# A change to a kernel

A Trainium2 kernel in raw Bass. Each change is traced through the code before it is run; then its result is given, and at the end why.

## The inputs

From the reference program:

~~~python
D_MODEL = 2048
BATCH = 1
SEQ = 256
DEPTH = 2
DEC_BATCH = 8
DEC_SEQ = 8
PAST_LEN = 2048
PAGE_SIZE = 128
N_META = 16
N_EVEN = (DEPTH + 1) // 2
N_ODD = DEPTH // 2
D_A = D_MODEL // 2
H_A = 8
BS_A = D_A // H_A
CONV_A = 4
C_RG = 8.0
D_B = D_MODEL // 2
H_B = 8
DK_B = D_B // H_B
DV_B = D_B // H_B
CHUNK_B = 64
LB_FLOOR = 1e-30
D_C = D_MODEL // 2
GROUP_C = 16
G_C = D_C // GROUP_C
P_C = 64
D_FF = ((8 * D_MODEL // 3 + 127) // 128) * 128
CONV_F = 3
EPS = 1e-6
EVEN_SPLITS = (D_A, D_A, D_B, D_B, D_B, D_B)
EVEN_SPLIT_IDX = tuple(int(v) for v in np.cumsum(EVEN_SPLITS)[:-1])
kernel_name = "hybrid_rglru_hgrn2_s5_convffn_step"
F32 = jnp.float32
~~~

The reference program's inputs, by name, type and shape:

~~~text
x_prompt: float32 [1, 256, 2048]
x_sample: float32 [8, 8, 2048]
state_a_conv: float32 [1, 8, 3, 1024]
state_a_h: float32 [1, 8, 1024]
state_b_S: float32 [1, 8, 8, 128, 128]
state_c_re: float32 [1, 8, 64, 64]
state_c_im: float32 [1, 8, 64, 64]
state_ffn_conv: float32 [2, 8, 2, 5504]
meta_tokens: float32 [16, 2048]
g_mix: float32 [2, 2048]
w_in_e: float32 [1, 2048, 6144]
conv_a_w: float32 [1, 4, 1024]
conv_a_b: float32 [1, 1024]
w_ra: float32 [1, 8, 128, 128]
b_ra: float32 [1, 8, 128]
w_ia: float32 [1, 8, 128, 128]
b_ia: float32 [1, 8, 128]
lam_a: float32 [1, 1024]
lb_logits: float32 [1, 1024]
gn_b: float32 [1, 1024]
w_out_e: float32 [1, 2048, 2048]
w_in_c: float32 [1, 2048, 1024]
lam_re: float32 [1, 64, 64]
lam_im: float32 [1, 64, 64]
log_dt: float32 [1, 64]
bmat_re: float32 [1, 64, 64, 16]
bmat_im: float32 [1, 64, 64, 16]
cmat_re: float32 [1, 64, 16, 64]
cmat_im: float32 [1, 64, 16, 64]
d_skip: float32 [1, 1024]
w_glu_v: float32 [1, 1024, 2048]
w_glu_g: float32 [1, 1024, 2048]
g_ffn: float32 [2, 2048]
w_up: float32 [2, 2048, 5504]
w_gate: float32 [2, 2048, 5504]
conv_f_w: float32 [2, 3, 5504]
conv_f_b: float32 [2, 5504]
w_down: float32 [2, 5504, 2048]
g_final: float32 [2048]
~~~

## The kernel

This version passes the check below. Parts that the changes do not touch are left out, as marked.

~~~python
import numpy as np
import concourse.bass as bass
from concourse import mybir
from contextlib import ExitStack
F32 = mybir.dt.float32
F32R = mybir.dt.float32r
U32 = mybir.dt.uint32
ALU = mybir.AluOpType
ACT = mybir.ActivationFunctionType
ds = bass.ds
P = 128
D = 2048
DC = D // P
META, SEQ = 16, 256
TP = META + SEQ
NS, LS = 8, 8
T = TP + NS * LS
DA = D // 2
HEADS = DA // P
FFC = 43
DFF = FFC * P
EPS = 1e-6
# ... lines 23 to 26 left out
PARTS = [(0, 15), (15, 14), (29, 14)]
G5, C5, P5 = 64, 16, 64
PAIRS = G5 // 2
CH = 16
POOL_PAIRS = 8
DVE_PAIRS = PAIRS - POOL_PAIRS
DEAD = META - 2
NCH = T // CH
PCH = TP // CH
LEVELS = (0, 1, 2, 4, 8, 16, 32, 64, 128, 256)
NLV = len(LEVELS)
LVR, LVT = 16, NLV + 1
LV_HALF = {5: 1, 6: 2, 7: 4, 8: 5, 9: 7, 10: 8}
LV_END = {4: 0, 6: 3, 8: 6, 10: 9}
DECAYS = {2: (0, 168), 4: (168, 84), 8: (252, 42), 16: (294, 17), 32: (311, 8), 64: (319, 4), 128: (323, 2)}
POOL_HEAD, DVE_HEAD = 9, 12
# ... lines 43 to 48 stand in the diff
COL = {}
# ... lines 50 to 54 left out
    COL[_name] = _n
# ... lines 56 to 59 left out
        self.eng, self.sem, self.base, self.k, self.i, self.per = eng, sem, 0, 0, None, 0
    def then(self, ins):
        ins.then_inc(self.sem, 1)
        self.k += 1
        if self.i is None:
            self.eng.wait_ge(self.sem, self.base + self.k)
        else:
            self.eng.wait_ge(self.sem, self.i * self.per + (self.base + self.k))
# ... lines 68 to 76 left out
    def enter(self, i, per, first=0):
        self.base += self.k - first * per
        self.k, self.i, self.per = 0, i, per
# ... lines 80 to 85 left out
        self.name, self.bodies, self.tiles, self.groups, self.banks = name, bodies, tiles, groups, banks
        self.tile0, self.group0 = tile0, group0
    def tile(self, i, j):
        return i * self.tiles + (self.tile0 + j)
    def slot_use(self, i, j):
        return i * (self.tiles // RING) + ((self.tile0 + j) // RING + 1)
    def group(self, i, r):
        return i * self.groups + (self.group0 + r)
    def bank(self, r):
        return r % self.banks
# ... lines 96 to 106 left out
def halves(n):
    return [(0, (n + 1) // 2), ((n + 1) // 2, n // 2)]
# ... lines 109 to 118 left out
STORES_A = len(conv_row_parts(216, 24)) + 2
STORES_F = len(conv_row_parts(774, 86))
STORES_C = 4
def build(nc, a, o):
    PH, _ = plan()
    ctx = ExitStack()
    with ctx:
        def sb(name, shape, dt=F32):
            return ctx.enter_context(nc.sbuf_tensor(name, shape, dt))
        def sem(name):
            return ctx.enter_context(nc.semaphore(name))
        X = sb("X", [P, DC, T])
# ... lines 131 to 134 left out
        ident = sb("ident", [P, P])
        ones = sb("ones", [P, P])
        masks = sb("masks", [P, 4])
        rs = sb("rs", [P, T])
# ... lines 139 to 146 left out
        def place(name, shape, at, dt=F32):
# ... lines 148 to 160 left out
        (XA, CT, IG, AA, HH, GA, Q, FZ, V, GB, SB, K, FM, QF, W, OB, TK, TV, TVM, WR, SS, SR, FE, FT, AT, AX, EM, M8) = union(
            at_u, ("XA", [P, 363]), ("CT", [P, 363]), ("IG", [P, T]), ("AA", [P, T]), ("HH", [P, T]), ("GA", [P, T]),
            ("Q", [P, T]), ("FZ", [P, T]), ("V", [P, T]), ("GB", [P, T]), ("SB", [P, T]), ("K", [P, 3 * P]),
            ("FM", [P, T]), ("QF", [P, T]), ("W", [P, T]), ("OB", [P, T]), ("TK", [P, 3, P]), ("TV", [P, 3, P]),
            ("TVM", [P, NS, P]), ("WR", [P, 2, P]), ("SS", [P, NS, P]), ("SR", [P, P]), ("FE", [P, NS]),
            ("FT", [P, 368]), ("AT", [P, T]), ("AX", [P, P + 2 * CH]), ("EM", [P, 339]), ("M8", [P, NS]))
# ... lines 167 to 169 left out
        UP, CV, GT, AC, SF, NCF, srow, orow = union(
            at_u, ("UP", [P, UPW]), ("CV", [P, UPW]), ("GT", [P, T]), ("AC", [P, T]),
            ("SF", [P, NS * 2, FFC]), ("NCF", [P, 1 + NS, 2, FFC]), ("srow", [P, 6, P]), ("orow", [P, 7, P]))
        xs, _ = place("xs", [P, 2, PAIRS, T], 0)
        U5, CTm, BTm, A5, A16, ys5, TT, cm5, m1v, st5, mp5 = union(
            at_u, ("U5", [P, 8, T]), ("CTm", [P, 8, 2, P]), ("BTm", [P, 8, 2, P]), ("A5", [P, 2, 2, PAIRS]),
            ("A16", [P, 2, 2, PAIRS]), ("ys5", [P, 2, T]), ("TT", [P, 3, PAIRS, CH]), ("cm5", [P, 2, 2, PAIRS]),
            ("m1v", [P, 2, DVE_PAIRS * PCH]), ("st5", [P, NS, 2, PAIRS]), ("mp5", [P, 2, 2, 144]))
# ... lines 178 to 180 left out
        fin5, = union(at_m1v, ("fin5", [P, 1 + NS, 2, PAIRS]))
        SC, = union(at_m1v + 4 * 2 * DVE_PAIRS * PCH, ("SC", [P, PCH, 2, PAIRS]))
# ... lines 183 to 190 left out
        wide = [ctx.enter_context(nc.psum_tensor(f"banks{2 * i}", [P, 2, 512], F32)) for i in range(2)]
        bank = [wide[i // 2][:, i % 2, :] for i in range(4)]
        bank += [ctx.enter_context(nc.psum_tensor(f"bank{i}", [P, 512], F32)) for i in range(4, 8)]
# ... lines 194 to 199 stand in the diff
        landed = [sem(f"landed{s}") for s in range(RING)]
# ... lines 201 to 203 left out
        evac = sem("evac")
        h_hi, h_lo = sem("h_hi"), sem("h_lo")
        act_hi, act_lo = sem("act_hi"), sem("act_lo")
# ... lines 207 to 216 left out
        out_dma = sem("out_dma")
# ... lines 218 to 223 left out
        vt, tv_copied, sr_copied = sem("vt"), sem("tv_copied"), sem("sr_copied")
        u_ready, s_done, inter = sem("u_ready"), sem("s_done"), sem("inter")
        sbg, oo, oms, oinv, osq, ob = sem("sbg"), sem("oo"), sem("oms"), sem("oinv"), sem("osq"), sem("ob")
        wr_in, ss_in, s_out = sem("wr_in"), sem("ss_in"), sem("s_out")
        up_in, cv0, cv2, gelu, prod = sem("up_in"), sem("cv0"), sem("cv2"), sem("gelu"), sem("prod")
        sf_in, sf_t, sf_c = sem("sf_in"), sem("sf_t"), sem("sf_c")
        nc_t, nc_c, nc_v = sem("nc_t"), sem("nc_c"), sem("nc_v")
        in5, a5v, a5a, t5, c5, x5, x5a = (sem(n) for n in ("in5", "a5v", "a5a", "t5", "c5", "x5", "x5a"))
        scan5, scan5p, a16, fs_t, fs_c, y5v, y5g = (sem(n) for n in ("scan5", "scan5p", "a16", "fs_t", "fs_c", "y5v", "y5g"))
# ... lines 233 to 236 left out
        def one(t, c):
            return t[:, ds(c, 1), :].rearrange("p a t -> p (a t)")
        def part(t, c, r):
            return t[:, ds(c, 1), r, :].rearrange("p a t -> p (a t)")
        def col(name, k=0):
            return prm[:, COL[name] + k:COL[name] + k + 1]
# ... lines 243 to 248 left out
        def decays(h):
            if h == 1:
                return FM[:, 0:T]
            at, n = DECAYS[h]
# ... lines 253 to 255 left out
        def halves_of(t, h, half):
            return t.rearrange("p (b two w) -> p b two w", two=2, w=h)[:, :, half, :]
        EM_AT = {1: 0, 2: 168, 4: 252, 8: 294, 16: 311, 32: 319, 64: 323}
# ... lines 259 to 269 stand in the diff
                eng.tensor_tensor(m(prod0), A(0), prev, ALU.mult)
# ... lines 271 to 277 stand in the diff
                st.leave(LS - 1)
            with st.eng.Fori(0, CH - 1) as i:
                st.enter(i, 3)
# ... lines 281 to 290 stand in the diff
        @block.sync
        def _(e):
            flat = lambda x: x.rearrange("(c p) -> c p", p=P)
# ... lines 294 to 316 left out
            def load(ph, i, j, w, k0, kn, c):
                e.wait_ge(split, ph.tile(i, j) + 1)
                e.dma_start(raw[:, j % RING, 0:kn * P].rearrange("p (k n) -> p k n", k=kn),
                            w[k0 * P:(k0 + kn) * P, ds(c, P)].rearrange("(k p) n -> p k n", p=P)) \
                    .then_inc(landed[j % RING], 16)
            ph = ph_head = PH["head"]
            columns = [3 * DA, 2 * DA, 4 * DA, 0, 5 * DA, DA]
# ... lines 324 to 330 stand in the diff
                for p, (f0, n) in enumerate(PARTS):
                    with e.Fori(0, n) as i:
                        for j in range(4):
# ... lines 334 to 341 stand in the diff
                    load(PH["win"], i, j, a["w_in_c"][0], 8 * (j % 2), 8, i * (2 * P) + (j // 2) * P)
# ... lines 343 to 347 left out
        def _(e):
            sc = nc.scalar
            def round_tile(ph, i, j):
                e.wait_ge(landed[j % RING], (ph.slot_use(i, j) + 1) * 16)
                e.wait_ge(used, ph.tile(i, j) + 1 + RING)
                sc.activation(wh[:, j % RING, :], raw[:, j % RING, :], ACT.Copy).then_inc(rounded, 1)
            def hi_of_x(ph, i, r, g, c):
                e.wait_ge(evac, ph.group(i, r) + 1 + BANK_CREDIT)
                sc.activation(part(h, c, 0), one(X, c), ACT.Copy, scale=prm[:, ds(c + g, 1)]).then_inc(h_hi, 1)
            def norm_root(n):
                e.wait_ge(ms_inv, n + 1)
                sc.activation(rs[:], rs[:], ACT.Sqrt).then_inc(rstd, 1)
# ... lines 360 to 408 left out
            def end_of(i, j):
                n = i + 1
                if j == 0:
                    e.wait_ge(kt, n)
                    sc.activation(TK[:, 0:2, :], BM[0][:, 0:256].rearrange("p (a n) -> p a n", a=2), ACT.Copy)
                    sc.activation(TK[0:80, 2, :], BM[0][0:80, 256:384], ACT.Copy).then_inc(tk_copied, 1)
                    e.wait_ge(evac, ph.group(i, 5) + 1 + BANK_CREDIT)
                    sc.activation(GA[:], GA[:], ACT.Gelu_apprx_tanh).then_inc(ga, 1)
                if j == 1:
                    e.wait_ge(inter, n + 1)
                    sc.activation(OB[:], BO[:, 0:T], ACT.Copy)
                    sc.activation(W[:], BO[:, 0:T], ACT.Square).then_inc(oo, 1)
                    e.wait_ge(u_ready, n)
                    e.wait_ge(s_out, i * 32 + 16)
                    sc.activation(SR[:], BA[0][:, 0:P], ACT.Copy).then_inc(sr_copied, 1)
                if j == 2:
# ... lines 425 to 446 stand in the diff
                        hi_of_x(ph, i, j // 2, COL["g_ffn"], i * 2 + j // 2)
            def store_rows(src, parts, dst_p, dst_s):
# ... lines 449 to 475 stand in the diff
                                              scale=dcol("conv_f_w", i, (l * 3 + 2) * FFC + f0),
                                              bias=dcol("conv_f_b", i, l * FFC + f0)).then_inc(cv0, 1)
                            if j == 2:
                                e.wait_ge(cv2, i + (cc + 1))
                                sc.activation(CV[:, 0:UPW - 2], CV[:, 0:UPW - 2], ACT.Gelu_apprx_tanh).then_inc(gelu, 1)
# ... lines 481 to 507 stand in the diff
# ... lines 508 to 518 left out
            for k, c in enumerate(YORDER):
# ... lines 520 to 522 left out
                sc.activation(act[:, c, 0, :], ys5[:, k % 2], ACT.Copy).then_inc(act_hi, 1)
            for s in range(9):
                e.wait_ge(fs_t, s + 1)
                sc.activation(io5o[:, s, :], BM[s % 2][0:2 * PAIRS, 0:P], ACT.Copy).then_inc(fs_c, 1)
            e.wait_ge(fs_c, 9)
            for r, (np_, ns_) in enumerate((("p_c_re", "s_c_re"), ("p_c_im", "s_c_im"))):
# ... lines 529 to 541 stand in the diff
            for c in range(DC):
                e.wait_ge(y_t, c + 1)
                sc.activation(yo[:, 0:2, c * P:(c + 1) * P], bank[c % 2][:, 0:256].rearrange("p (a n) -> p a n", a=2), ACT.Copy)
                sc.activation(yo[0:64, 2, c * P:(c + 1) * P], bank[c % 2][0:64, 256:384], ACT.Copy).then_inc(y_c, 1)
# ... lines 546 to 672 left out
        def _(e):
            v = nc.vector
            st = Steps(e, dchain)
            def split_tile(ph, i, j):
                e.wait_ge(rounded, ph.tile(i, j) + 1 + RING)
                v.tensor_tensor(wl[:, j % RING, :], raw[:, j % RING, :], wh[:, j % RING, :].bitcast(F32), ALU.subtract) \
                    .then_inc(split, 1)
# ... lines 680 to 686 left out
            def norm_inverse(n):
                e.wait_ge(ms_done, n + 1)
                st.then(v.tensor_scalar(rs[:], BO[:, 0:T], 1.0 / D, EPS, ALU.mult, ALU.add))
                v.reciprocal(rs[:], rs[:]).then_inc(ms_inv, 1)
                e.wait_ge(rstd, n + 1)
# ... lines 692 to 836 left out
            def end_of(i, j):
# ... lines 838 to 853 left out
                if j == 3:
                    e.wait_ge(act_hi, i * 2 + 1)
# ... lines 856 to 862 stand in the diff
                    st.then(v.tensor_tensor(OB[:], OB[:], SB[:], ALU.mult))
                    v.tensor_tensor(OB[:], OB[:], GB[:], ALU.mult).then_inc(ob, 1)
                    e.wait_ge(act_hi, i * 2 + 2)
                    v.tensor_tensor(part(act, i * 2 + 1, 1), OB[:], part(act, i * 2 + 1, 0).bitcast(F32), ALU.subtract).then_inc(act_lo, 1)
            head(0, False)
            with e.Fori(1, HEADS) as i:
# ... lines 869 to 904 stand in the diff
                                v.tensor_tensor(UP[:, 2:2 + TP], pv[:, 0:TP], rs[:, 0:TP], ALU.mult)
                                v.tensor_tensor(UPs[:, :, 2:2 + LS], samples(pv), samples(rs), ALU.mult).then_inc(evac, 1)
# ... lines 907 to 916 left out
                            if j == 3:
                                multiplied(ph, i, 3)
                                v.tensor_tensor(GT[:], bank[1][:, 0:T], rs[:], ALU.mult).then_inc(evac, 1)
                                e.wait_ge(evac, ph.group(i, 1) + 1 + BANK_CREDIT)
                                e.wait_ge(gelu, i + (cc + 1))
                                v.tensor_tensor(AC[:, 0:TP], GT[:, 0:TP], CV[:, 0:TP], ALU.mult)
                                v.tensor_tensor(samples(AC), samples(GT), CVs[:, :, 0:LS], ALU.mult).then_inc(prod, 1)
# ... lines 924 to 953 stand in the diff
# ... lines 954 to 994 left out
            with e.Fori(2, ph.bodies) as i:
                for j in range(4):
# ... lines 997 to 1003 stand in the diff
# ... lines 1004 to 1025 left out
            v.tensor_copy(st5.rearrange("p s r k -> p (s r k)"), BM[1][:]).then_inc(c5, 1)
            e.wait_ge(c5, 10)
            e.wait_ge(x5a, 2 * PAIRS)
            st.then(v.tensor_copy(A5v, A5[:, :, :, POOL_PAIRS:PAIRS]))
# ... lines 1030 to 1037 stand in the diff
                end = lambda c: SC[:, ds(c, 1)].rearrange("p a r q -> p r (a q)")
# ... lines 1039 to 1048 left out
            def y_of(k):
# ... lines 1050 to 1057 stand in the diff
                v.tensor_tensor(act[:, c, 1, :], ys5[:, k % 2], act[:, c, 0, :].bitcast(F32), ALU.subtract).then_inc(act_lo, 1)
# ... lines 1059 to 1089 left out
                                       op0=ALU.mult, op1=ALU.mult).then_inc(yg_done, 1)
# ... lines 1091 to 1100 stand in the diff
                    pe.matmul(out, whi, lo, start=False, stop=False)
                    ins = pe.matmul(out, wlo, hi, start=False, stop=last and k == kn - 1)
                    if halfway is not None and k == kn // 2 - 1:
                        halfway()
                ins.then_inc(used, 1)
            def free(ph, i, r):
                e.wait_ge(evac, ph.group(i, r) + (1 + BANK_CREDIT - ph.banks))
            def from_h(k0):
                return lambda k: (h[:, k0 + k, 0, :], h[:, k0 + k, 1, :])
            def from_act(k0):
                return lambda k: (act[:, k0 + k, 0, :], act[:, k0 + k, 1, :])
            def mean_squares(n):
                e.wait_ge(ssq_added, (n + 1) * DC)
                pe.matmul(BO[:, 0:T], ones[:], ssq[:], start=True, stop=True).then_inc(ms_done, 1)
# ... lines 1115 to 1157 left out
            def head(i, ended):
                n = i + 1
                for j in range(12):
                    if j % 2 == 0:
                        free(ph, i, j // 2)
                    half = None
                    if j in LV_HALF:
                        half = lambda: level(i, LV_HALF[j])
                    elif j == 0 and ended:
                        half = lambda: keys_turned(i - 1)
                    tile(ph, i, j, 8, from_h(8 * (j % 2)), ph.bank(j // 2), j % 2 == 0, j % 2 == 1, half)
                    if j in LV_END:
                        level(i, LV_END[j])
# ... lines 1171 to 1176 stand in the diff
                            ins = pe.transpose(BO[0:w, k * P:(k + 1) * P], V[:, k * P:k * P + w], ident[:])
# ... lines 1178 to 1183 left out
            def keys_turned(i):
                e.wait_ge(ks_end, i + 1)
                e.wait_ge(gates_read, i + 1)
                for k in range(3):
                    w = min(P, T - k * P)
                    ins = pe.transpose(BM[0][0:w, k * P:(k + 1) * P], K[:, k * P:k * P + w], ident[:])
                ins.then_inc(kt, 1)
            def end_of(i, j):
# ... lines 1192 to 1215 left out
                if j == 3:
# ... lines 1217 to 1285 stand in the diff
                ins = pe.transpose(BM[0][:, k * PAIRS:(k + 1) * PAIRS], r5[:, r, :], ident[0:PAIRS, 0:PAIRS])
            ins.then_inc(t5, 1)
            for b in range(8):
# ... lines 1289 to 1292 left out
                src = (CX if b < 4 else BX)[:, b % 4 // 2]
# ... lines 1294 to 1303 left out
            for k in range(PAIRS):
                j, q = k // 4, k % 4
                for r in range(2):
                    if k >= 2:
                        e.wait_ge(x5a, 2 * (k - 2) + r + 1)
# ... lines 1309 to 1321 stand in the diff
                    pair = 4 * YORDER[k] + q
                    if pair < POOL_PAIRS:
                        e.wait_ge(zp_made, pair + 1)
                        z = ZP[:, pair % ZP_RING]
# ... lines 1326 to 1333 stand in the diff
            for k in range(YHELD):
# ... lines 1335 to 1341 left out
            e.wait_ge(y5v, YBANK.index(6) + 1)
            e.wait_ge(carried, 1)
            for s in range(9):
                if s >= 2:
                    e.wait_ge(fs_c, s - 1)
# ... lines 1347 to 1356 stand in the diff
# ... lines 1357 to 1385 left out
~~~

## The check

Each version is built for the chip and then run in the instruction-level simulator with its race detector on. The run must end, and the outputs must be finite and agree with the reference within bounds. A version can fail by a data race, a semaphore race, a deadlock, NaN or inf, wrong values, a read of memory that it has not written, or a refusal by the build. The simulator fills memory that was never written with NaN and refuses most reads of bytes that still belong to an earlier tile.

## Change 1, to the kernel above

~~~diff
--- before.py
+++ after.py
@@ -43,6 +43,7 @@
 CREDIT = 4
 BANK_CREDIT = 3
 ZV_RING, ZP_RING = 7, 2
+WOUT_BANK = (0, 1, 2, 4)
 YORDER = (2, 3, 0, 4, 5, 1, 6, 7)
 YBANK = (2, 3, 4, 5, 6, 7, 2, 3)
 YHELD = 6
@@ -194,6 +195,7 @@
         BA = (bank[3], bank[4])
         BM = (bank[5], bank[6])
         BO = bank[7]
+        TB = bank[4:8]
         m0v, sumv = wide
         A5v = BO[:, 0:4 * DVE_PAIRS].rearrange("p (k r q) -> p k r q", k=2, r=2)
         SP = wide[0][:, :, 0:DVE_PAIRS * CH].rearrange("p r (q c) -> p r q c", c=CH)
@@ -259,11 +261,15 @@
         XAs, CTs = padded(XA, 3 + TP, 3 + LS), padded(CT, 3 + TP, 3 + LS)
         UPs, CVs = padded(UP, 2 + TP, 2 + LS), padded(CV, 2 + TP, 2 + LS)
         NORMS = {"head": 0, "up00": 1, "win": 2, "up10": 3, "final": 4}
-        xp5 = xs[:, :, :, 0:TP].rearrange("p r q (c w) -> p r q c w", w=CH)
-        xs5 = xs[:, :, :, TP:T].rearrange("p r q (s w) -> p r q s w", w=LS)
+        xp5 = xs[:, :, :, 0:TP].rearrange("p r q (w c) -> p r q w c", c=PCH)
+        xs5 = xs[:, :, :, TP:T].rearrange("p r q (w s) -> p r q w s", s=NS)
+        def by_step(t):
+            return t[:, 0:TP].rearrange("p (c w) -> p w c", w=CH), t[:, TP:T].rearrange("p (s w) -> p w s", w=LS)
+        def stepped(t):
+            return t[:, 0:TP].rearrange("p (w c) -> p w c", c=PCH), t[:, TP:T].rearrange("p (w s) -> p w s", s=NS)
         def scan_local(eng, st, q0, q1, coef, prod0, prod1, total):
             nq = q1 - q0
-            at = lambda v, w: v[:, :, q0:q1, :, ds(w, 1)].rearrange("p r q c a -> p r q (c a)")
+            at = lambda v, w: v[:, :, q0:q1, ds(w, 1), :].rearrange("p r q a c -> p r q (a c)")
             def step(prev, cur, cols):
                 A = lambda k: coef[:, k].unsqueeze(3).to_broadcast([P, 2, nq, cols])
                 m = lambda t: t[:, :, 0:nq * cols].rearrange("p r (q c) -> p r q c", c=cols)
@@ -271,7 +277,7 @@
                 st.then(eng.tensor_tensor(m(prod1)[:, ::-1], A(1)[:, ::-1], prev, ALU.mult))
                 st.then(eng.tensor_tensor(m(total), m(prod0), m(prod1), ALU.add))
                 st.then(eng.tensor_tensor(cur, cur, m(total), ALU.add))
-            step(st5.rearrange("p s r q -> p r q s")[:, :, q0:q1], xs5[:, :, q0:q1, :, 0], NS)
+            step(st5.rearrange("p s r q -> p r q s")[:, :, q0:q1], xs5[:, :, q0:q1, 0, :], NS)
             with st.eng.Fori(0, LS - 1) as i:
                 st.enter(i, 3)
                 step(at(xs5, i), at(xs5, i + 1), NS)
@@ -281,10 +287,10 @@
                 step(at(xp5, i), at(xp5, i + 1), PCH)
                 st.leave(CH - 1)
         def spread(eng, z, q, states):
-            S = states.unsqueeze(3).to_broadcast([P, 2, CH, CH])
+            S = states.unsqueeze(2).to_broadcast([P, 2, CH, CH])
             for k, planes in enumerate((TT[:, 1::-1, q, :], TT[:, 2:0:-1, q, :])):
-                ins = eng.tensor_tensor(z[:, 2 * k:2 * k + 2, :].rearrange("p k (c w) -> p k c w", w=CH),
-                                        planes.unsqueeze(2).to_broadcast([P, 2, CH, CH]), S, ALU.mult)
+                ins = eng.tensor_tensor(z[:, 2 * k:2 * k + 2, :].rearrange("p k (w c) -> p k w c", w=CH),
+                                        planes.unsqueeze(3).to_broadcast([P, 2, CH, CH]), S, ALU.mult)
             return ins
         def place_of(q):
             return 4 * YORDER.index(q // 4) + q % 4 + 1
@@ -324,7 +330,9 @@
             with e.Fori(0, HEADS) as i:
                 for j in range(12):
                     load(ph, i, j, a["w_in_e"][0], 8 * (j % 2), 8, (i + 1) * P + (columns[j // 2] - P))
-            with e.Fori(0, 8) as i:
+            for t in range(8):
+                load(PH["wout"], t // 4, t % 4, a["w_out_e"][0], 8 * (t // 4), 8, t % 4 * P)
+            with e.Fori(2, 8) as i:
                 for j in range(4):
                     load(PH["wout"], i, j, a["w_out_e"][0], 8 * (j % 2), 8, i * (2 * P) + (j // 2) * P)
             def ffn(l):
@@ -334,8 +342,8 @@
                             load(PH[f"up{l}{p}"], i, j, a["w_up" if j < 2 else "w_gate"][l], 8 * (j % 2), 8, i * P + f0 * P)
                     with e.Fori(0, 8) as i:
                         for j in range(4):
-                            k0, kn = halves(n)[j % 2]
-                            load(PH[f"down{l}{p}"], i, j, a["w_down"][l], f0 + k0, kn, i * (2 * P) + (j // 2) * P)
+                            k0, kn = halves(n)[j // 2]
+                            load(PH[f"down{l}{p}"], i, j, a["w_down"][l], f0 + k0, kn, i * (2 * P) + j % 2 * P)
             ffn(0)
             with e.Fori(0, 4) as i:
                 for j in range(4):
@@ -425,22 +433,28 @@
                     e.wait_ge(oa, n)
                     sc.activation(part(act, i * 2, 0), HH[:], ACT.Copy).then_inc(act_hi, 1)
                 if j == 5:
-                    e.wait_ge(s_done, n * NS + NS)
-                    e.wait_ge(sr_copied, n)
-                    e.dma_start(o["p_b_S"][0, 0, ds(i, 1)].rearrange("a k v -> k (a v)"), SR[:]).then_inc(s_out, 16)
-                    e.dma_start(o["s_b_S"][0, :, ds(i, 1)].rearrange("s a k v -> k s (a v)"), SS[:]).then_inc(s_out, 16)
                     e.wait_ge(oinv, n)
                     sc.activation(SB[:], SB[:], ACT.Sqrt).then_inc(osq, 1)
                 if j == 6:
                     e.wait_ge(ob, n)
                     sc.activation(part(act, i * 2 + 1, 0), OB[:], ACT.Copy).then_inc(act_hi, 1)
+                    e.wait_ge(s_done, n * NS + NS)
+                    e.wait_ge(sr_copied, n)
+                    e.dma_start(o["p_b_S"][0, 0, ds(i, 1)].rearrange("a k v -> k (a v)"), SR[:]).then_inc(s_out, 16)
+                    e.dma_start(o["s_b_S"][0, :, ds(i, 1)].rearrange("s a k v -> k s (a v)"), SS[:]).then_inc(s_out, 16)
             head(0, False)
             with e.Fori(1, HEADS) as i:
                 head(i, True)
-            for j in range(7):
-                end_of(HEADS - 1, j)
             ph = PH["wout"]
-            with e.Fori(0, ph.bodies) as i:
+            for t, stages in enumerate(((0,), (1, 2, 5), (6,), (), (), (), (), ())):
+                for j in stages if t == 0 else ():
+                    end_of(HEADS - 1, j)
+                round_tile(ph, t // 4, t % 4)
+                for j in stages if t else ():
+                    end_of(HEADS - 1, j)
+                if t >= 4:
+                    hi_of_x(ph, (t - 4) // 2, t % 2, COL["g_ffn"], t - 4)
+            def wout(i):
                 for j in range(4):
                     round_tile(ph, i, j)
                     if j % 2:
@@ -449,27 +463,42 @@
                 for q, r0, n, whose, to in parts:
                     dst = dst_p if whose == "p" else dst_s
                     e.dma_start(dst[to:to + n], src[r0:r0 + n, q, :]).then_inc(out_dma, 16)
+            def past_copied(l, qs):
+                for q in qs:
+                    w = min(P, 688 - q * P)
+                    e.wait_ge(sf_t, l * 6 + q + 1)
+                    sc.activation(SF.rearrange("p a f -> p (a f)")[:, q * P:q * P + w], TB[q % 4][:, 0:w], ACT.Copy).then_inc(sf_c, 1)
+            def last_copied(l, qs):
+                for q in qs:
+                    w = min(P, 774 - q * P)
+                    e.wait_ge(nc_t, 3 + l * 7 + q + 1)
+                    sc.activation(orow[0:w, q, :], TB[q % 4][0:w, 0:P], ACT.Copy).then_inc(nc_c, 1)
+            with e.Fori(2, 4) as i:
+                wout(i)
             for q in range(3):
                 w = (P, 216 - P, 72)[q]
                 e.wait_ge(nc_t, q + 1)
-                sc.activation(orow[0:w, q, :], BM[q % 2][0:w, 0:P], ACT.Copy).then_inc(nc_c, 1)
+                sc.activation(orow[0:w, q, :], TB[q][0:w, 0:P], ACT.Copy).then_inc(nc_c, 1)
             e.wait_ge(nc_c, 3)
             store_rows(orow, conv_row_parts(216, 24), o["p_a_conv"][0].rearrange("s r (c p) -> (s r c) p", p=P),
                        o["s_a_conv"][0].rearrange("s r (c p) -> (s r c) p", p=P))
             e.dma_start(o["p_a_h"][0].rearrange("s (c p) -> (s c) p", p=P), orow[0:8, 2, :]).then_inc(out_dma, 16)
             e.dma_start(o["s_a_h"][0].rearrange("s (c p) -> (s c) p", p=P), orow[8:72, 2, :]).then_inc(out_dma, 16)
+            wout(4)
+            past_copied(0, range(0, 4))
+            wout(5)
+            past_copied(0, range(4, 6))
+            with e.Fori(6, 8) as i:
+                wout(i)
             def ffn(l, gnext):
-                for q in range(6):
-                    w = min(P, 688 - q * P)
-                    e.wait_ge(sf_t, l * 6 + q + 1)
-                    sc.activation(SF.rearrange("p a f -> p (a f)")[:, q * P:q * P + w], BM[q % 2][:, 0:w], ACT.Copy).then_inc(sf_c, 1)
-                norm_root(NORMS[f"up{l}0"])
                 for p, (f0, n) in enumerate(PARTS):
                     ph = PH[f"up{l}{p}"]
                     cc = l * FFC + f0
-                    with e.Fori(0, n) as i:
+                    def up(i, first=False):
                         for j in range(4):
                             round_tile(ph, i, j)
+                            if first and j == 1:
+                                norm_root(NORMS[f"up{l}0"])
                             if j == 1:
                                 e.wait_ge(up_in, i + (cc + 1))
                                 sc.activation(CV[:, 0:UPW - 2], UP[:, 2:UPW], ACT.Identity,
@@ -481,27 +510,41 @@
                             if j == 3:
                                 e.wait_ge(prod, i + (cc + 1))
                                 sc.activation(part(act, i, 0), AC[:], ACT.Copy).then_inc(act_hi, 1)
+                    if p == 0:
+                        up(0, True)
+                    with e.Fori(int(p == 0), n) as i:
+                        up(i)
                     ph = PH[f"down{l}{p}"]
                     last = p == len(PARTS) - 1
-                    with e.Fori(0, ph.bodies - (last and l == 1)) as i:
+                    def down(i):
                         for j in range(4):
                             round_tile(ph, i, j)
-                            if last and gnext is not None and j % 2:
-                                hi_of_x(ph, i, j // 2, gnext, i * 2 + j // 2)
-                e.wait_ge(out_dma, 16 * (STORES_A if l == 0 else STORES_A + STORES_F + STORES_C))
-                for q in range(7):
-                    w = min(P, 774 - q * P)
-                    e.wait_ge(nc_t, 3 + l * 7 + q + 1)
-                    sc.activation(orow[0:w, q, :], BM[q % 2][0:w, 0:P], ACT.Copy).then_inc(nc_c, 1)
-                e.wait_ge(nc_c, 3 + l * 7 + 7)
+                            if last and gnext is not None and j >= 2:
+                                hi_of_x(ph, i, j - 2, gnext, i * 2 + j - 2)
+                    if last:
+                        with e.Fori(0, 4) as i:
+                            down(i)
+                        e.wait_ge(out_dma, 16 * (STORES_A if l == 0 else STORES_A + STORES_F + STORES_C))
+                        last_copied(l, range(0, 4))
+                        down(4)
+                        last_copied(l, range(4, 7))
+                        e.wait_ge(nc_c, 3 + l * 7 + 7)
+                        store_last(l)
+                        with e.Fori(5, ph.bodies - (l == 1)) as i:
+                            down(i)
+                    else:
+                        with e.Fori(0, ph.bodies) as i:
+                            down(i)
+            def store_last(l):
                 store_rows(orow, conv_row_parts(774, 86), o["p_f_conv"][l].rearrange("s r (c p) -> (s r c) p", p=P),
                            o["s_f_conv"][l].rearrange("s r (c p) -> (s r c) p", p=P))
             ffn(0, COL["g_mix"] + DC)
-            norm_root(NORMS["win"])
             ph = PH["win"]
-            with e.Fori(0, 2) as i:
+            for i in range(2):
                 for j in range(4):
                     round_tile(ph, i, j)
+                    if i == 0 and j == 1:
+                        norm_root(NORMS["win"])
             e.wait_ge(a5v, 1)
             sc.activation(r5[:, 3, 0:2], r5[:, 2, 0:2], ACT.Exp).then_inc(a5a, 1)
             e.wait_ge(a5v, 2)
@@ -529,13 +572,20 @@
                 e.dma_start(o[np_][0, 0].rearrange("(q g) p -> q (g p)", g=2), io5o[32 * r:32 * r + 32, 0, :]).then_inc(out_dma, 16)
                 e.dma_start(o[ns_][0].rearrange("s (q g) p -> q s (g p)", g=2), io5o[32 * r:32 * r + 32, 1:9, :]).then_inc(out_dma, 16)
             ph = PH["glu"]
-            with e.Fori(0, ph.bodies) as i:
+            def glu(i):
                 for j in range(4):
                     round_tile(ph, i, j)
                     if j % 2:
                         e.wait_ge(used, ph.tile(i, j) + 1 + CREDIT)
                         sc.activation(GS[:], bank[j][:, 0:T], ACT.Sigmoid).then_inc(gsig, 1)
                         hi_of_x(ph, i, j, COL["g_ffn"] + DC, i * 2 + j // 2)
+            with e.Fori(0, 4) as i:
+                glu(i)
+            past_copied(1, range(0, 4))
+            glu(4)
+            past_copied(1, range(4, 6))
+            with e.Fori(5, 8) as i:
+                glu(i)
             ffn(1, None)
             norm_root(NORMS["final"])
             e.wait_ge(out_dma, 16 * (STORES_A + 2 * STORES_F + STORES_C))
@@ -856,7 +906,7 @@
                     v.tensor_tensor(part(act, i * 2, 1), HH[:], part(act, i * 2, 0).bitcast(F32), ALU.subtract).then_inc(act_lo, 1)
                 if j == 5:
                     e.wait_ge(oms, n)
-                    st.then(v.tensor_scalar(SB[:], BM[1][:, 0:T], 1.0 / P, EPS, ALU.mult, ALU.add))
+                    st.then(v.tensor_scalar(SB[:], BO[:, 0:T], 1.0 / P, EPS, ALU.mult, ALU.add))
                     v.reciprocal(SB[:], SB[:]).then_inc(oinv, 1)
                 if j == 6:
                     e.wait_ge(osq, n)
@@ -869,36 +919,42 @@
                 st.enter(i, DVE_HEAD, 1)
                 head(i, True)
                 st.leave(HEADS)
-            for j in range(-1, 7):
-                end_of(HEADS - 1, j)
-            def add_to_x(ph, i, r, j, g, norm):
+            def add_to_x(ph, i, r, j, g, norm, b=None):
                 c = i * 2 + r
                 multiplied(ph, i, j)
-                v.tensor_tensor(one(X, c), one(X, c), bank[ph.bank(r)][:, 0:T], ALU.add).then_inc(evac, 1)
+                v.tensor_tensor(one(X, c), one(X, c), bank[ph.bank(r) if b is None else b][:, 0:T], ALU.add).then_inc(evac, 1)
                 if g is not None:
                     lo_of_x(c, g, i * 2 + (norm * DC + r + 1))
             ph = PH["wout"]
-            with e.Fori(0, ph.bodies) as i:
+            end_of(HEADS - 1, -1)
+            end_of(HEADS - 1, 1)
+            for t, stages in enumerate(((5, 2, 3), (6,), (), (), (), (), (), ())):
+                split_tile(ph, t // 4, t % 4)
+                for j in stages:
+                    end_of(HEADS - 1, j)
+                if t >= 4:
+                    add_to_x(ph, (t - 4) // 2, t % 2, t % 4, COL["g_ffn"], 1, WOUT_BANK[t - 4])
+            with e.Fori(2, ph.bodies) as i:
                 for j in range(4):
                     split_tile(ph, i, j)
                     if j % 2:
                         add_to_x(ph, i, j // 2, j, COL["g_ffn"], 1)
             def ffn(l, gnext, norm_next):
-                if l == 0:
-                    e.wait_ge(nc_t, 3)
-                e.wait_ge(s_out, 32 * HEADS + 16)
-                v.memset(UP[:, 0:2], 0.0)
-                norm_inverse(NORMS[f"up{l}0"])
-                e.wait_ge(sf_c, 6 * (l + 1))
                 for p, (f0, n) in enumerate(PARTS):
                     ph = PH[f"up{l}{p}"]
                     cc = l * FFC + f0
                     slots = 16 + l * 8 + cc
                     w = lambda i, k: dcol("conv_f_w", i, (l * 3 + k) * FFC + f0)
-                    with e.Fori(0, n) as i:
-                        st.enter(i, 1)
+                    def up(i, first=False):
                         for j in range(4):
                             split_tile(ph, i, j)
+                            if first and j == 1:
+                                if l == 0:
+                                    e.wait_ge(nc_t, 3)
+                                e.wait_ge(s_out, 32 * HEADS + 16)
+                                v.memset(UP[:, 0:2], 0.0)
+                                norm_inverse(NORMS[f"up{l}0"])
+                                e.wait_ge(sf_c, 6 * (l + 1))
                             if j == 1:
                                 multiplied(ph, i, 1)
                                 pv = bank[0][:, 0:T]
@@ -924,30 +980,40 @@
                                 e.wait_ge(prod, i + (cc + 1))
                                 e.wait_ge(act_hi, i + (slots + 1))
                                 v.tensor_tensor(part(act, i, 1), AC[:], part(act, i, 0).bitcast(F32), ALU.subtract).then_inc(act_lo, 1)
+                    peeled = int(p == 0)
+                    if peeled:
+                        up(0, True)
+                    with e.Fori(peeled, n) as i:
+                        st.enter(i, 1, peeled)
+                        up(i)
                         st.leave(n)
                     ph = PH[f"down{l}{p}"]
                     last = p == len(PARTS) - 1
+                    if last:
+                        v.tensor_copy(NCF[:, 0, 0, 0:1], NCF[:, 0, 0, 0:1]).then_inc(nc_v, 1)
                     g = gnext if last else None
                     end = last and l == 1
                     with e.Fori(0, ph.bodies - end) as i:
                         for j in range(4):
                             split_tile(ph, i, j)
-                            if j % 2:
-                                add_to_x(ph, i, j // 2, j, g, norm_next)
+                            if j >= 2:
+                                add_to_x(ph, i, j - 2, j, g, norm_next)
                     if end:
                         for r in range(2):
-                            add_to_x(ph, ph.bodies - 1, r, 2 * r + 1, None, norm_next)
-                v.tensor_copy(NCF[:, 0, 0, 0:1], NCF[:, 0, 0, 0:1]).then_inc(nc_v, 1)
+                            add_to_x(ph, ph.bodies - 1, r, 2 + r, None, norm_next)
             ffn(0, COL["g_mix"] + DC, 2)
-            norm_inverse(NORMS["win"])
-            e.wait_ge(out_dma, 16 * (STORES_A + STORES_F))
             ph = PH["win"]
-            with e.Fori(0, 2) as i:
+            for i in range(2):
                 for j in range(4):
                     split_tile(ph, i, j)
+                    if i == 0 and j == 1:
+                        norm_inverse(NORMS["win"])
+                        e.wait_ge(out_dma, 16 * (STORES_A + STORES_F))
                     if j % 2:
                         multiplied(ph, i, j)
-                        v.tensor_tensor(one(U5, i * 2 + j // 2), bank[ph.bank(j // 2)][:, 0:T], rs[:], ALU.mult).then_inc(evac, 1)
+                        for to, x, y in zip(stepped(one(U5, i * 2 + j // 2)), by_step(bank[ph.bank(j // 2)]), by_step(rs)):
+                            ins = v.tensor_tensor(to, x, y, ALU.mult)
+                        ins.then_inc(evac, 1)
             R = lambda k: r5[:, k, :]
             e.wait_ge(in5, 16 * 9)
             v.memset(BX[:], 0.0)
@@ -997,7 +1063,9 @@
                     split_tile(ph, i, j)
                     if j % 2:
                         multiplied(ph, i, j)
-                        v.tensor_tensor(one(U5, i * 2 + j // 2), bank[ph.bank(j // 2)][:, 0:T], rs[:], ALU.mult).then_inc(evac, 1)
+                        for to, x, y in zip(stepped(one(U5, i * 2 + j // 2)), by_step(bank[ph.bank(j // 2)]), by_step(rs)):
+                            ins = v.tensor_tensor(to, x, y, ALU.mult)
+                        ins.then_inc(evac, 1)
             e.wait_ge(t5, 1)
             az = BM[0][:, 0:4 * PAIRS].rearrange("p (k n) -> p k n", k=4)
             v.tensor_copy(A5[:, 0, 0, :], az[:, 0, :])
@@ -1030,8 +1098,8 @@
             scan_local(v, st, POOL_PAIRS, PAIRS, A5v, m0v, m1v, sumv)
             v.memset(tiny[:, 11, 6:7], 0.0).then_inc(scan5, 1)
             e.wait_ge(scan5p, 1)
-            v.tensor_copy(fin5[:, 1:1 + NS].rearrange("p s r q -> p r q s"), xs[:, :, :, TP + LS - 1:T:LS])
-            st.then(v.tensor_copy(SC.rearrange("p c r q -> p r q c"), xs[:, :, :, CH - 1:TP:CH]))
+            v.tensor_copy(fin5[:, 1:1 + NS].rearrange("p s r q -> p r q s"), xs5[:, :, :, LS - 1, :])
+            st.then(v.tensor_copy(SC.rearrange("p c r q -> p r q c"), xp5[:, :, :, CH - 1, :]))
             e.wait_ge(a16, 1)
             with e.Fori(0, PCH - 1) as i:
                 st.enter(i, 3)
@@ -1050,8 +1118,9 @@
                 if k >= 2:
                     e.wait_ge(act_lo, 16 + FFC + k - 1)
                 e.wait_ge(z_used, 4 * (k + 1))
-                v.scalar_tensor_tensor(out=ys5[:, k % 2], in0=U5[:, YORDER[k], :], scalar=col("d_skip", YORDER[k]),
-                                       in1=bank[YBANK[k]][:, 0:T], op0=ALU.mult, op1=ALU.add).then_inc(y5v, 1)
+                for to, x, y in zip(by_step(ys5[:, k % 2]), stepped(U5[:, YORDER[k], :]), stepped(bank[YBANK[k]])):
+                    ins = v.scalar_tensor_tensor(out=to, in0=x, scalar=col("d_skip", YORDER[k]), in1=y, op0=ALU.mult, op1=ALU.add)
+                ins.then_inc(y5v, 1)
             def y_lo(k):
                 c = YORDER[k]
                 e.wait_ge(act_hi, 16 + FFC + k + 1)
@@ -1091,10 +1160,12 @@
         @block.tensor
         def _(e):
             pe = nc.tensor
-            def tile(ph, i, j, kn, x, b, first, last, halfway=None, t0=0):
+            def tile(ph, i, j, kn, x, b, first, last, halfway=None, t0=0, before_last=None):
                 e.wait_ge(split, ph.tile(i, j) + 1 + CREDIT)
                 slot, out = j % RING, bank[b][:, t0:T]
                 for k in range(kn):
+                    if before_last is not None and k == kn - 1:
+                        before_last()
                     hi, lo = (half[:, t0:T] for half in x(k))
                     whi, wlo = wh[:, slot, k * P:(k + 1) * P], wl[:, slot, k * P:(k + 1) * P]
                     pe.matmul(out, whi, hi, start=first and k == 0, stop=False)
@@ -1171,6 +1242,8 @@
                     if ended:
                         end_of(i - 1, j)
                     if j == 7:
+                        if ended:
+                            e.wait_ge(oinv, i)
                         e.wait_ge(evac, ph.group(i, 2) + 1 + BANK_CREDIT)
                         for k in range(3):
                             w = min(P, T - k * P)
@@ -1217,69 +1290,112 @@
                     e.wait_ge(sr_copied, n)
                 if j == 5:
                     e.wait_ge(oo, n)
-                    e.wait_ge(s_done, n * NS + NS)
-                    pe.matmul(BM[1][:, 0:T], ones[:], W[:], start=True, stop=True).then_inc(oms, 1)
+                    pe.matmul(BO[:, 0:T], ones[:], W[:], start=True, stop=True).then_inc(oms, 1)
             e.wait_ge(masks_made, 1)
             head(0, False)
             with e.Fori(1, HEADS) as i:
                 head(i, True)
-            keys_turned(HEADS - 1)
-            for j in range(6):
-                end_of(HEADS - 1, j)
-            mixed = lambda k0: (lambda k: (act[:, (2 * (k0 + k)) if k0 + k < 8 else (2 * (k0 + k - 8) + 1), 0, :],
-                                           act[:, (2 * (k0 + k)) if k0 + k < 8 else (2 * (k0 + k - 8) + 1), 1, :]))
-            e.wait_ge(act_lo, 2 * HEADS)
+            def mixed(half):
+                return lambda k: (act[:, 2 * k + half, 0, :], act[:, 2 * k + half, 1, :])
             ph = PH["wout"]
-            with e.Fori(0, ph.bodies) as i:
+            e.wait_ge(evac, ph.group(0, 0) + BANK_CREDIT)
+            for t in range(8):
+                half = None
+                if t == 0:
+                    half = lambda: keys_turned(HEADS - 1)
+                if t == 1:
+                    half = lambda: end_of(HEADS - 1, 5)
+                if t == 4:
+                    e.wait_ge(act_lo, 2 * HEADS)
+                tile(ph, t // 4, t % 4, 8, mixed(t // 4), WOUT_BANK[t % 4], t < 4, t >= 4, half,
+                     before_last=(lambda: e.wait_ge(act_lo, 2 * HEADS - 1)) if t == 0 else None)
+                if t < 2:
+                    end_of(HEADS - 1, t)
+            def wout(i):
                 for j in range(4):
                     if j % 2 == 0:
                         free(ph, i, j // 2)
-                    tile(ph, i, j, 8, mixed(8 * (j % 2)), ph.bank(j // 2), j % 2 == 0, j % 2 == 1)
+                    tile(ph, i, j, 8, mixed(j % 2), ph.bank(j // 2), j % 2 == 0, j % 2 == 1)
+            def past_turned(l, qs):
+                for q in qs:
+                    w = min(P, 688 - q * P)
+                    if q >= 4:
+                        e.wait_ge(sf_c, l * 6 + q - 3)
+                    pe.transpose(TB[q % 4][:, 0:w], srow[0:w, q, :], ident[0:w, 0:w]).then_inc(sf_t, 1)
+            def last_turned(l, qs):
+                flat = NCF.rearrange("p s r f -> p (s r f)")
+                for q in qs:
+                    w = min(P, 774 - q * P)
+                    if q >= 4:
+                        e.wait_ge(nc_c, 3 + l * 7 + q - 3)
+                    pe.transpose(TB[q % 4][0:w, 0:P], flat[:, q * P:q * P + w], ident[:]).then_inc(nc_t, 1)
+            with e.Fori(2, 4) as i:
+                wout(i)
             flatn = ncva.rearrange("p s r c -> p (s r c)")
             for q, src in enumerate((flatn[:, 0:P], flatn[:, P:216], hlast.rearrange("p s c -> p (s c)"))):
-                if q == 2:
-                    e.wait_ge(nc_c, 1)
-                pe.transpose(BM[q % 2][0:src.shape[1], 0:P], src, ident[:]).then_inc(nc_t, 1)
+                pe.transpose(TB[q][0:src.shape[1], 0:P], src, ident[:]).then_inc(nc_t, 1)
+            wout(4)
+            e.wait_ge(sf_in, 16 * 6)
+            e.wait_ge(nc_c, 3)
+            past_turned(0, range(0, 4))
+            wout(5)
+            past_turned(0, range(4, 6))
+            with e.Fori(6, 8) as i:
+                wout(i)
             def ffn(l):
-                e.wait_ge(sf_in, 16 * 6 * (l + 1))
-                for q in range(6):
-                    w = min(P, 688 - q * P)
-                    if q >= 2 or l == 0:
-                        e.wait_ge(sf_c, l * 6 + q - 1) if q >= 2 else e.wait_ge(nc_c, 3)
-                    pe.transpose(BM[q % 2][:, 0:w], srow[0:w, q, :], ident[0:w, 0:w]).then_inc(sf_t, 1)
-                mean_squares(NORMS[f"up{l}0"])
-                e.wait_ge(h_lo, DC * (2 if l == 0 else 4))
+                split_h = DC * (2 if l == 0 else 4)
                 for p, (f0, n) in enumerate(PARTS):
                     ph = PH[f"up{l}{p}"]
-                    with e.Fori(0, n) as i:
+                    def up(i, first=False):
                         for j in range(4):
                             if j % 2 == 0:
                                 free(ph, i, j // 2)
+                            if first and j < 2:
+                                e.wait_ge(h_lo, split_h - (DC // 2 if j == 0 else 0))
                             tile(ph, i, j, 8, from_h(8 * (j % 2)), ph.bank(j // 2), j % 2 == 0, j % 2 == 1, None, l * DEAD)
-                    e.wait_ge(act_lo, 16 + l * 8 + l * FFC + f0 + n)
+                            if first and j == 1:
+                                mean_squares(NORMS[f"up{l}0"])
+                    if p == 0:
+                        up(0, True)
+                    with e.Fori(int(p == 0), n) as i:
+                        up(i)
+                    made = 16 + l * 8 + l * FFC + f0
                     ph = PH[f"down{l}{p}"]
-                    with e.Fori(0, ph.bodies) as i:
+                    def down(i):
                         for j in range(4):
-                            k0, kn = halves(n)[j % 2]
-                            if j % 2 == 0:
-                                free(ph, i, j // 2)
-                            tile(ph, i, j, kn, from_act(k0), ph.bank(j // 2), j % 2 == 0, j % 2 == 1, None, l * DEAD)
-                flat = NCF.rearrange("p s r f -> p (s r f)")
-                e.wait_ge(nc_v, l + 1)
-                for q in range(7):
-                    w = min(P, 774 - q * P)
-                    if q >= 2:
-                        e.wait_ge(nc_c, 3 + l * 7 + q - 1)
-                    pe.transpose(BM[q % 2][0:w, 0:P], flat[:, q * P:q * P + w], ident[:]).then_inc(nc_t, 1)
+                            k0, kn = halves(n)[j // 2]
+                            if j < 2:
+                                free(ph, i, j)
+                            if j in (0, 2):
+                                e.wait_ge(act_lo, made + k0 + kn)
+                            tile(ph, i, j, kn, from_act(k0), ph.bank(j % 2), j < 2, j >= 2, None, l * DEAD)
+                    if p < len(PARTS) - 1:
+                        with e.Fori(0, ph.bodies) as i:
+                            down(i)
+                    else:
+                        with e.Fori(0, 4) as i:
+                            down(i)
+                        e.wait_ge(nc_v, l + 1)
+                        e.wait_ge(sf_c, 6 * (l + 1))
+                        last_turned(l, range(0, 4))
+                        down(4)
+                        last_turned(l, range(4, 7))
+                        with e.Fori(5, ph.bodies) as i:
+                            down(i)
             ffn(0)
-            mean_squares(NORMS["win"])
-            e.wait_ge(h_lo, 3 * DC)
             ph = PH["win"]
-            with e.Fori(0, ph.bodies) as i:
+            def win(i, first=False):
                 for j in range(4):
                     if j % 2 == 0:
                         free(ph, i, j // 2)
+                    if first and j < 2:
+                        e.wait_ge(h_lo, 3 * DC - (DC // 2 if j == 0 else 0))
                     tile(ph, i, j, 8, from_h(8 * (j % 2)), ph.bank(j // 2), j % 2 == 0, j % 2 == 1)
+                    if first and j == 1:
+                        mean_squares(NORMS["win"])
+            win(0, True)
+            with e.Fori(1, ph.bodies) as i:
+                win(i)
             e.wait_ge(nc_c, 10)
             e.wait_ge(a5v, 5)
             for k, r in enumerate((12, 13, 8, 9)):
@@ -1309,13 +1425,12 @@
                     pe.matmul((BA if k % 2 == 0 else BM)[r][:, 0:T], BTm[32 * q:32 * q + 32, j, r, :],
                               U5[32 * q:32 * q + 32, j, :], start=True, stop=True).then_inc(x5, 1)
             e.wait_ge(x5a, 2 * PAIRS)
-            def read_out(k, q, r, z, t0, start, stop):
-                return pe.matmul(bank[YBANK[k]][32 * q:32 * q + 32, t0:t0 + z.shape[-1]], CTm[:, YORDER[k], r, 32 * q:32 * q + 32],
-                                 z, start=start, stop=stop)
+            def read_out(k, q, r, out, z, start, stop):
+                return pe.matmul(out, CTm[:, YORDER[k], r, 32 * q:32 * q + 32], z, start=start, stop=stop)
             def y_local(k):
                 for q in range(4):
                     for r in range(2):
-                        ins = read_out(k, q, r, xs[:, r, 4 * YORDER[k] + q, :], 0, r == 0, False)
+                        ins = read_out(k, q, r, bank[YBANK[k]][32 * q:32 * q + 32, 0:T], xs[:, r, 4 * YORDER[k] + q, :], r == 0, False)
                 return ins
             def y_carried(k):
                 for q in range(4):
@@ -1326,8 +1441,9 @@
                     else:
                         e.wait_ge(zv_made, pair - POOL_PAIRS + 1)
                         z = ZV[:, (pair - POOL_PAIRS) % ZV_RING]
+                    out = stepped(bank[YBANK[k]])[0][32 * q:32 * q + 32, :, 1:PCH]
                     for m in range(4):
-                        ins = read_out(k, q, m // 2, z[:, m, :], CH, False, m == 3)
+                        ins = read_out(k, q, m // 2, out, z[:, m, :].rearrange("p (w c) -> p w c", w=CH), False, m == 3)
                     ins.then_inc(z_used, 1)
             e.wait_ge(scan5p, 1)
             e.wait_ge(scan5, 1)
@@ -1347,10 +1463,18 @@
                 pe.transpose(BM[s % 2][0:2 * PAIRS, 0:P], fin5[:, s].rearrange("p r q -> p (r q)"), ident[:]).then_inc(fs_t, 1)
             e.wait_ge(act_lo, 16 + FFC + 8)
             ph = PH["glu"]
-            with e.Fori(0, ph.bodies) as i:
+            def glu(i):
                 for j in range(4):
                     free(ph, i, j)
                     tile(ph, i, j, 8, from_act(0), j, True, True, None, DEAD)
+            with e.Fori(0, 4) as i:
+                glu(i)
+            e.wait_ge(sf_in, 16 * 6 * 2)
+            past_turned(1, range(0, 4))
+            glu(4)
+            past_turned(1, range(4, 6))
+            with e.Fori(5, 8) as i:
+                glu(i)
             ffn(1)
             mean_squares(NORMS["final"])
             for c in range(DC):
~~~

### Trace

1. The hunks in order.
   - Constants: `WOUT_BANK = (0, 1, 2, 4)`. `TB = bank[4:8]`.
   - S5 layout: `xp5`, `xs5`, `scan_local` and `spread` go from token order to step order, with `by_step` and `stepped` as views.
   - SP queue: wout's first eight loads are reordered, four of half 0 and then four of half 1. Down's loads are reordered by `j // 2`.
   - ACT: the s_out stores move from stage 5 to stage 6. Head 7's tail is interleaved with wout tiles 0 to 7. `past_copied`, `last_copied`, peeled `up`, split `down`, split `glu`.
   - DVE: `oms` is read from `BO` instead of `BM[1]`. Head 7's tail is interleaved with wout. `add_to_x` takes a bank. `up` is peeled, U5 and y go through the new views.
   - PE: `before_last` is added. `e.wait_ge(oinv, i)` is added at j = 7. Stage 5 writes `BO`. Wout tiles 0 to 7 carry head 7's tail. Transposes move to `TB`, and read_out takes its output view.

2. Load order against use order for wout. The SP queue loads t with row block `8 * (t // 4)` and column `t % 4 * P`. PE uses `mixed(t // 4)` and `WOUT_BANK[t % 4]`, starting at t < 4 and stopping at t >= 4. With t = 0, rows 0 to 7 meet the even act chunks 0, 2 .. 14. With t = 4, rows 8 to 15 meet the odd chunks 1, 3 .. 15. The old `mixed` mapped k0 + k < 8 to 2k and the rest to 2(k0 + k - 8) + 1, so the pairing is unchanged. DVE adds `WOUT_BANK[t - 4]` into column c = ((t - 4) // 2) * 2 + t % 2, giving 0, 1, 2, 3 for t = 4..7. The arithmetic agrees.

3. Is the lo half of act chunks 0 to 12 ready when tile t = 0 starts on PE? The first wait there is `e.wait_ge(split, ph.tile(i, j) + 1 + CREDIT)`. DVE issues wout's `split_tile` for t = 0 after `head(7, True)` and after `end_of(HEADS - 1, -1)` and `end_of(HEADS - 1, 1)`, so head 6's act_lo increments stand before it in DVE's strict FIFO. Chunk 14 alone is covered separately, by `before_last`, which waits `act_lo` for `2 * HEADS - 1` = 15.

4. Who supplies act_lo = 15? The printed increments are two per head: stage 3 of DVE's `end_of`, `v.tensor_tensor(part(act, i * 2, 1), ...).then_inc(act_lo, 1)`, and stage 6, on chunk `i * 2 + 1`. Heads 0 to 6 supply 14. The later waits start from 16 + ..., which matches two per head over eight heads. So the fifteenth comes only from head 7's stage 3, or from stage 6 after it.

5. Where does DVE reach head 7's stage 3? The printed schedule is `enumerate(((5, 2, 3), (6,), (), ...))`. For t = 0 DVE does `split_tile(ph, 0, 0)`, then `end_of(7, 5)`, then `end_of(7, 2)`, then `end_of(7, 3)`. Stage 5 begins with `e.wait_ge(oms, n)`, n = 8. DVE cannot pass to stages 2 and 3 until oms is 8.

6. Who supplies oms = 8? PE's stage 5: `pe.matmul(BO[:, 0:T], ones[:], W[:], ...).then_inc(oms, 1)`, once per head. Heads 0 to 6 give 7, through `end_of(i - 1, j)` inside `head(i, True)` for i = 1..7. The eighth needs `end_of(7, 5)` on PE. The old code ran `for j in range(6): end_of(HEADS - 1, j)` before wout. The new code calls it in one place: `if t == 1: half = lambda: end_of(HEADS - 1, 5)`. The two calls after the tiles, `if t < 2: end_of(HEADS - 1, t)`, give stages 0 and 1 only.

7. Does PE reach the half of t = 1 before it needs act_lo = 15? Tile t = 0 runs k = 0..7. At k = 3, `halfway()` runs `keys_turned(7)`, which touches `BM[0]` and `kt`, and no oms. At k = 7, `before_last()` issues `e.wait_ge(act_lo, 15)`. Tile t = 1 follows only after that wait.
   Could the lambda bind late and run stage 5 in tile 0? `half` is passed to `tile` as a value and called within that same call, with `keys_turned(HEADS - 1)` as its body, so no.

8. The two queues together:
   - PE, tile 0, k = 7: waits act_lo >= 15, holding 14.
   - DVE, t = 0, stage 5: waits oms >= 8, holding 7.
   - act_lo's fifteenth increment stands behind DVE's stage 5, and oms's eighth stands behind PE's wait.
   
   Could ACT break the cycle? ACT increments act_hi, oo, osq and rounded, among others, in this stretch, neither oms nor act_lo. Could another engine's printed line feed either count? None does. The cycle is closed and independent of timing. The `Fori` counts are fixed, so it is met on every schedule.

9. Check that the run gets that far. In-loop stage 5 at j = 5 writes `BO`, and PE at j = 7 waits `oinv` >= i before its transposes overwrite it. ACT reads BO into `OB` and `W` before `oo`, and PE's stage 5 waits `oo`. DVE's in-head stage order stands in lines left out, so whether `oinv` arrives in time there cannot be seen; a failure there would also be a stall. What PE does to BO in the levels is likewise not printed.

10. Remaining places, briefly.
    - `xp5` with `(w c)`: stepped writes of U5, the read of `xs5[..., 0, :]` and `SC` from `xp5[:, :, :, CH - 1, :]` use one order, and `out[:, :, 1:PCH]` takes 16 steps by 16 chunks from z's `(w c)`, 256 columns each. Consistent.
    - `down` with j // 2 halves: SP loads `halves(n)[j // 2]`, PE accumulates into `bank(j % 2)` with start at j < 2, and DVE adds at j >= 2. Consistent.
    - `past_turned` for q = 4 waits sf_c >= 1 before reusing `TB[0]`. That closes.
    - `Fori(peeled, n)` with `st.enter(i, 1, peeled)` lowers the base by first × per. Consistent.

11. Weighing. The layout and bank changes close on the printed lines. The cross-wait between PE's `before_last` on act_lo 15 and DVE's stage order (5, 2, 3) does not: it is certain and comes before anything in ffn or S5. The Trainium skill's page on debugging hangs names an unsatisfiable set of semaphore waits as a usual cause. The forecast is a deadlock as wout's first tile meets head 7's tail.

Verdict before the run: it deadlocks (chance of passing: 3 in 100).

### Result

The version deadlocked.

~~~text
DeadlockException: Deadlock detected!
simulate(): machine quiescent with 10 timeline(s) still parked — deadlock:
  Core 0: DVE waits for PE, PE waits for DVE.
  The program has branches, so an instruction said to be still to come may never run.
  Core 0: DVE is stuck at I-4000 (TensorTensor, kernel.py:804): used (Sem106) is 100 and must be >= 140. PE I-6627 (Matmult, kernel.py:1173) would add 1, but comes 28 instructions after I-6597, where PE is stuck; 115 more instructions would add to it.
  Core 0: PE is stuck at I-6597 (EventSemaphore, just before kernel.py:1171): evac (Sem107) is 50 and must be >= 51. DVE I-4000 (TensorTensor, kernel.py:804) would add 1, but DVE is stuck at it; 44 more instructions would add to it.
  Core 0: SP is stuck at I-10541 (FusedRegOps, just before kernel.py:325): split (Sem105) is 104 and must be >= 105. DVE I-4017 (TensorTensor, kernel.py:728) would add 1, but comes 10 instructions after I-4000, where DVE is stuck; 83 more instructions would add to it.
  Core 0: ACT is stuck at I-1170 (Activation, kernel.py:421): kt (Sem150) is 7 and must be >= 8. PE I-6614 (Matmult, kernel.py:1262) would add 1, but comes 16 instructions after I-6597, whe
~~~

## Trying a fix

PE stands at wout's first tile: evac 51 is group 48 plus `BANK_CREDIT`, so head 7's last group is missing. Its supplier, DVE, wants used 140; 96 head tiles gave 100. `end_of` reads `ph` when called, now `PH["wout"]`: tile 7 * 4 + 11 + 96 = 135 replaces 7 * 12 + 11 = 95, forty too many. The changed line is `ph = PH["wout"]` before the tail. ACT's stage 0 repeats it with `ph.group(i, 5)`. Step 8's cycle stands behind. Further, `round_tile` likely prepares one ring ahead and waits for the current tile's use, so act_lo 15 cannot follow round or split 0. A repair keeps head's `ph` through the tail and supplies chunk 14 before tile 0's last product; binding `ph` later covers left-out stages too. The message is cut at ACT.

~~~diff
--- before.py
+++ after.py
@@ -446,13 +446,14 @@
             with e.Fori(1, HEADS) as i:
                 head(i, True)
-            ph = PH["wout"]
-            for t, stages in enumerate(((0,), (1, 2, 5), (6,), (), (), (), (), ())):
+            ph_out = PH["wout"]
+            for t, stages in enumerate(((0, 1, 2), (5,), (6,), (), (), (), (), ())):
                 for j in stages if t == 0 else ():
                     end_of(HEADS - 1, j)
-                round_tile(ph, t // 4, t % 4)
+                round_tile(ph_out, t // 4, t % 4)
                 for j in stages if t else ():
                     end_of(HEADS - 1, j)
                 if t >= 4:
-                    hi_of_x(ph, (t - 4) // 2, t % 2, COL["g_ffn"], t - 4)
+                    hi_of_x(ph_out, (t - 4) // 2, t % 2, COL["g_ffn"], t - 4)
+            ph = PH["wout"]
             def wout(i):
                 for j in range(4):
@@ -926,13 +927,14 @@
                 if g is not None:
                     lo_of_x(c, g, i * 2 + (norm * DC + r + 1))
-            ph = PH["wout"]
-            end_of(HEADS - 1, -1)
-            end_of(HEADS - 1, 1)
-            for t, stages in enumerate(((5, 2, 3), (6,), (), (), (), (), (), ())):
-                split_tile(ph, t // 4, t % 4)
+            ph_out = PH["wout"]
+            for j in (-1, 1, 2, 3):
+                end_of(HEADS - 1, j)
+            for t, stages in enumerate(((5,), (6,), (), (), (), (), (), ())):
+                split_tile(ph_out, t // 4, t % 4)
                 for j in stages:
                     end_of(HEADS - 1, j)
                 if t >= 4:
-                    add_to_x(ph, (t - 4) // 2, t % 2, t % 4, COL["g_ffn"], 1, WOUT_BANK[t - 4])
+                    add_to_x(ph_out, (t - 4) // 2, t % 2, t % 4, COL["g_ffn"], 1, WOUT_BANK[t - 4])
+            ph = PH["wout"]
             with e.Fori(2, ph.bodies) as i:
                 for j in range(4):
@@ -1298,6 +1300,10 @@
             def mixed(half):
                 return lambda k: (act[:, 2 * k + half, 0, :], act[:, 2 * k + half, 1, :])
-            ph = PH["wout"]
-            e.wait_ge(evac, ph.group(0, 0) + BANK_CREDIT)
+            ph_out = PH["wout"]
+            def last_head_mixed():
+                end_of(HEADS - 1, 0)
+                end_of(HEADS - 1, 1)
+                e.wait_ge(act_lo, 2 * HEADS - 1)
+            e.wait_ge(evac, ph_out.group(0, 0) + BANK_CREDIT)
             for t in range(8):
                 half = None
@@ -1308,8 +1314,7 @@
                 if t == 4:
                     e.wait_ge(act_lo, 2 * HEADS)
-                tile(ph, t // 4, t % 4, 8, mixed(t // 4), WOUT_BANK[t % 4], t < 4, t >= 4, half,
-                     before_last=(lambda: e.wait_ge(act_lo, 2 * HEADS - 1)) if t == 0 else None)
-                if t < 2:
-                    end_of(HEADS - 1, t)
+                tile(ph_out, t // 4, t % 4, 8, mixed(t // 4), WOUT_BANK[t % 4], t < 4, t >= 4, half,
+                     before_last=last_head_mixed if t == 0 else None)
+            ph = PH["wout"]
             def wout(i):
                 for j in range(4):
~~~

Head 7's waits become 100 and 51 again. PE turns the keys and runs stages 0 and 1 inside tile 0; ACT does 0, 1, 2 and DVE -1, 1, 2, 3 before any wait on tile 0, so act_lo reaches 15. Stage 5 then finds oo set, and stage 6 precedes tile 4. The wout interleave stays. Left-out stages may wait on more than is seen, and the later transposes and S5 layout have not run yet, so a hidden fault remains quite possible. Chance of passing: 58 in 100.

The patched version passed the check.

The run confirms the patch as a whole, not each hunk, and not on a chip. It cures the fault. PE's stages 0 and 1 now stand before tile 0's last product; whether they must cannot be seen, since ACT's stage 1, ahead of its stage 2, waits for `inter`, which only lines left out raise. What `round_tile` prepares is inferred, since the value of `RING` is left out, and the patch also rests on DVE's stages -1, 1 and 2, which are left out. "The changed line" is wrong: `ph = PH["wout"]` is unchanged; the calls moved below it. For t = 4 and 5 `add_to_x` still names tiles 0 and 1; if `round_tile` works as inferred, the `split_tile` ahead of it already waits, through `round_tile`, for the use of tiles 4 and 5.

## Why change 1 failed

A nested function reads a closed-over name such as `ph` when it is called, not when it is defined. On DVE and ACT the old calls of head 7's tail stood ahead of `ph = PH["wout"]`, and that order protected their waits. A chip would stall on the same waits; the Trainium skill's page on debugging hangs lists unsatisfiable semaphore waits as a cause.

The trace in hindsight. Deadlock was forecast by another cause; the trace never examined the rebinding of `ph`.

Step 3 is false: "The first wait there is `e.wait_ge(split" overlooks the printed `evac` wait, where PE stopped. Nor does the `split` wait order tile 0 after wout's `split_tile`: it asks for 96 + 1 + 4 = 101, and `split` stood at 104 before DVE reached that call. Step 8, "it is met on every schedule", is false: DVE stopped in the tail before the loop, and PE before tile 0.

The cycle of steps 4 to 8 (`act_lo` 15 against `oms` 8) follows from printed lines but lies behind the reported wait and was not run. The patched version lacks it, since there `end_of(HEADS - 1, 3)` comes before the loop, and so before stage 5. Step 9 left open whether `oinv` arrives in time inside the loop. The run answers that: `used` at 100 means that all 96 head tiles were multiplied, so PE passed that wait in each head that has it.

To carry over. When calls to a nested function are moved past a rebinding of a name it closes over, such as `ph`, recompute each wait and each operand in it that uses the name, with the new binding. Do this before tracing later waits.
